# A change to a kernel

A Trainium2 kernel in Tile. Each change is traced through the code before it is run; then its result is given, and at the end why.

## The inputs

From the reference program:

~~~python
D_MODEL = 2048
BATCH = 1
SEQ = 256
DEPTH = 2
N_A_LAYERS = DEPTH // 2
N_B_LAYERS = DEPTH - N_A_LAYERS
CHUNK = 128
A_WIDTH = D_MODEL
A_GROUPS = 8
A_GROUP_DIM = A_WIDTH // A_GROUPS
HEAD_DIM = 64
N_Q_HEADS = D_MODEL // HEAD_DIM
N_KV_HEADS = 4
Q_PER_KV = N_Q_HEADS // N_KV_HEADS
WINDOW = 128
ROPE_THETA = 10000.0
D_FF = 4 * D_MODEL
LN_EPS = 1e-5
DEEPNORM_ALPHA = (2.0 * DEPTH) ** 0.25
DEEPNORM_BETA = (8.0 * DEPTH) ** -0.25
kernel_name = "yoco_sgu_swa_sink_deepnorm_trunk"
_drawn_inputs = setup_inputs
def setup_inputs(seed: int = 0) -> dict:
    key = jax.random.key(seed)
    ks = jax.random.split(key, 20)
    f32 = jnp.float32
    def nrm(k, shape, scale):
        return jax.random.normal(k, shape, f32) * scale
    x = jax.random.normal(ks[0], (BATCH, SEQ, D_MODEL), f32)
    a_w_in = nrm(ks[1], (N_A_LAYERS, D_MODEL, 2 * A_WIDTH), D_MODEL ** -0.5)
    a_b_in = nrm(ks[2], (N_A_LAYERS, 2 * A_WIDTH), 0.02)
    a_ln_v_g = 1.0 + nrm(ks[3], (N_A_LAYERS, A_WIDTH), 0.02)
    a_ln_v_b = nrm(ks[4], (N_A_LAYERS, A_WIDTH), 0.02)
    a_w_s = nrm(ks[5], (N_A_LAYERS, A_GROUPS, CHUNK, CHUNK), CHUNK ** -0.5)
    a_b_s = 1.0 + nrm(ks[6], (N_A_LAYERS, A_GROUPS, CHUNK), 0.1)
    a_w_out = nrm(ks[7], (N_A_LAYERS, A_WIDTH, D_MODEL), DEEPNORM_BETA * A_WIDTH ** -0.5)
    w_k = nrm(ks[8], (D_MODEL, N_KV_HEADS * HEAD_DIM), D_MODEL ** -0.5)
    w_v = nrm(ks[9], (D_MODEL, N_KV_HEADS * HEAD_DIM), DEEPNORM_BETA * D_MODEL ** -0.5)
    kv_w = jnp.concatenate([w_k, w_v], axis=-1)
    kv_b = nrm(ks[10], (2 * N_KV_HEADS * HEAD_DIM,), 0.02)
    b_w_q = nrm(ks[11], (N_B_LAYERS, D_MODEL, N_Q_HEADS * HEAD_DIM), D_MODEL ** -0.5)
    b_b_q = nrm(ks[12], (N_B_LAYERS, N_Q_HEADS * HEAD_DIM), 0.02)
    b_sinks = nrm(ks[13], (N_B_LAYERS, N_Q_HEADS), 1.0)
    b_w_o = nrm(ks[14], (N_B_LAYERS, N_Q_HEADS * HEAD_DIM, D_MODEL),
                DEEPNORM_BETA * (N_Q_HEADS * HEAD_DIM) ** -0.5)
    mlp_w_up = nrm(ks[15], (DEPTH, D_MODEL, D_FF), DEEPNORM_BETA * D_MODEL ** -0.5)
    mlp_w_down = nrm(ks[16], (DEPTH, D_FF, D_MODEL), DEEPNORM_BETA * D_FF ** -0.5)
    ln_g = 1.0 + nrm(ks[17], (DEPTH, 2, D_MODEL), 0.02)
    ln_b = nrm(ks[18], (DEPTH, 2, D_MODEL), 0.02)
    return {"x": x, "a_w_in": a_w_in, "a_b_in": a_b_in, "a_ln_v_g": a_ln_v_g,
            "a_ln_v_b": a_ln_v_b, "a_w_s": a_w_s, "a_b_s": a_b_s, "a_w_out": a_w_out,
            "kv_w": kv_w, "kv_b": kv_b, "b_w_q": b_w_q, "b_b_q": b_b_q,
            "b_sinks": b_sinks, "b_w_o": b_w_o, "mlp_w_up": mlp_w_up,
            "mlp_w_down": mlp_w_down, "ln_g": ln_g, "ln_b": ln_b}
def setup_inputs(seed=0):
    import zlib
    import numpy as np
    out = dict(_drawn_inputs(seed))
    spreads = {}
    factors = {'a_b_in': 8.0,
     'a_ln_v_g': 31.234,
     'a_ln_v_b': 31.882,
     'kv_b': 7.821,
     'b_b_q': 64.0,
     'b_sinks': 8.0,
     'a_b_s': 3.63,
     'b_w_q': 2.919}
    for name, (base, spread) in spreads.items():
        noise = np.random.default_rng([zlib.crc32(name.encode()), seed]).standard_normal(out[name].shape)
        drawn = base * np.exp(spread * noise) if base else spread * noise
        out[name] = __import__('jax').numpy.asarray(drawn.astype(out[name].dtype))
    for name, factor in factors.items():
        out[name] = (out[name] * factor).astype(out[name].dtype)
    return out
~~~

## The kernel

This version passes the check below. Parts that the changes do not touch are left out, as marked.

~~~python
from contextlib import ExitStack
from functools import partial
import numpy as np
import concourse.bass as bass
import concourse.tile as tile
from concourse import mybir
from concourse._compat import with_exitstack
from concourse.masks import make_identity
F32 = mybir.dt.float32
F32R = mybir.dt.float32r
AF = mybir.ActivationFunctionType
ALU = mybir.AluOpType
AX = mybir.AxisListType
P = 128
S = 256
NT = S // P
D = 2048
NK = D // P
DFF = 4 * D
CHUNKS = ((1024, 1),) * 7 + ((1024, 0),)
HD = 64
NQH = D // HD
NKV = 4
QPK = NQH // NKV
NG = 8
ALPHA = 4.0 ** 0.25
EPS = 1e-5
NEG = -3.0e38
TILE = 1024
RAW = 4
SLOTS = 5
EXTRA_SLOTS = 4
STATIONARY = (0, 7, 5, 4, 6, 2, 3)
HELD = (0, 2, 3, 4)
SCORES = (3, 5, 7)
FLIPS = (7, 9, 11)
VALUES = (9, 11, 13)
TAIL_LEAD = 6
TAIL_TURNS = (11, 12, 13, 13)
HEAD_LEAD = 8
HEAD_TURNS = (5, 7, 7, 8)
KV_TURNS = (4, 5, 6, 7)
def down_steps(groups, rounds):
    plain = [("plain", (n, i)) for n in range(2 * rounds, 4) for i in range(2 * groups)]
    if not rounds:
        return plain
    steps = []
    for part in (range(4), range(4, 7)):
        steps += [("strassen", (g, o)) for g in range(groups) for o in part]
    every = -(-len(steps) // len(plain))
    out = []
    for i, step in enumerate(steps):
        out.append(step)
        if (i + 1) % every == 0 and plain:
            out.append(plain.pop(0))
    return out + plain
class Weights:
    def __init__(self, tc, pool, wide, tiles, homes, operands):
        self.tc, self.nc, self.pool, self.wide = tc, tc.nc, pool, wide
        self.tiles, self.homes, self.operands = tiles, homes, operands
        self.others = []
        self.later = []
        self.borrowed, self.borrowed_from = [], 0
        self.raw, self.parts, self.held = {}, {}, []
        self.n_raw = self.n_split = self.n_used = 0
        self.free = {"w": SLOTS, "extra": 0}
        self.free_raw = RAW
        self.pairs = []
        self.extra, self.extra_end = None, 0
        self.in_order = False
    def lend(self, pool, end):
        self.extra, self.extra_end = pool, end
        self.free["extra"] = EXTRA_SLOTS
    def borrow(self, tile, first):
        self.borrowed, self.borrowed_from = [(tile[:, i, 0], tile[:, i, 1]) for i in range(4)], first
    def _place(self, n):
        if n >= self.borrowed_from and self.borrowed:
            return "borrowed", *self.borrowed.pop(0)
        for kind, pool, bufs in (("extra", self.extra, EXTRA_SLOTS), ("w", self.pool, SLOTS)):
            left = self.extra_end - n
            if self.free[kind] and (0 < left <= EXTRA_SLOTS or left > 2 * EXTRA_SLOTS
                                    if kind == "extra" else not 0 < left <= EXTRA_SLOTS):
                self.free[kind] -= 1
                return kind, *(pool.tile([P, TILE], F32R, tag=f"w_{part}", bufs=bufs, name=f"w_{part}")
                               for part in ("hi", "lo"))
        return None
    def ahead(self, n_split=None):
        nc = self.nc
        n_split = len(self.operands) if n_split is None else n_split
        while self.n_split < min(n_split, len(self.operands)):
            place = self._place(self.n_split)
            if place is None:
                break
            kind, hi, lo = place
# ... lines 95 to 109 left out
            self.n_split += 1
    def end(self, n):
        self.raw.pop(n)
        if self.homes[n] == "w":
            self.free_raw += 1
            return
        for pair in self.pairs:
            if n in pair[1]:
                pair[2].append(n)
        self.pairs = [pair for pair in self.pairs if len(pair[2]) < 2]
    def pieces(self, n):
        return [slice(0, TILE // 2), slice(TILE // 2, TILE)] if n == 0 else [slice(0, TILE)]
    def load(self, n):
        while self.n_raw < min(n, len(self.tiles)):
            if self.homes[self.n_raw] == "w":
# ... lines 125 to 127 left out
                raw = self.pool.tile([P, TILE], F32, tag="w_raw", bufs=RAW, name="w_raw")
            else:
                if not self.pairs or len(self.pairs[-1][1]) == 2:
                    if len(self.pairs) == 2:
                        break
                    self.pairs.append((self.wide.tile([P, 2, TILE], F32, tag="wide", name="w_wide"),
                                       [], []))
                pair, began, _ = self.pairs[-1]
                raw = pair[:, len(began)]
                began.append(self.n_raw)
            for s in self.pieces(self.n_raw):
                self.dma(raw[:, s], self.tiles[self.n_raw][:, s])
            self.raw[self.n_raw] = raw
            self.n_raw += 1
            if self.others:
                self.dma(*self.others.pop(0))
    def dma(self, out, in_):
        self.tc.keep_in_program_order(self.nc.sync.dma_start(out=out, in_=in_))
    def get(self, ahead=None):
        n = self.n_used
        self.n_used += 1
        self.ahead(None if ahead is None else n + 1 + ahead)
        self.load(len(self.tiles))
        for stages in self.later:
            stages.pop(0)()
        self.later[:] = [stages for stages in self.later if stages]
        hi, lo, kind = self.parts.pop(n)
        self.held.append(kind)
        return hi, lo
    def release(self):
        kind = self.held.pop(0)
        if kind != "borrowed":
            self.free[kind] += 1
@with_exitstack
def trunk(ctx: ExitStack, tc: tile.TileContext, t, out):
    nc = tc.nc
    const = ctx.enter_context(tc.tile_pool(name="const", bufs=1))
    wpool = ctx.enter_context(tc.tile_pool(name="wpool", bufs=1))
    big = ctx.enter_context(tc.tile_pool(name="big", bufs=1))
    bc = ctx.enter_context(tc.tile_pool(name="bc", bufs=2))
    work = ctx.enter_context(tc.tile_pool(name="work", bufs=2))
    small = ctx.enter_context(tc.tile_pool(name="small", bufs=2))
    psum = ctx.enter_context(tc.tile_pool(name="psum", bufs=2, space=bass.MemoryType.PSUM))
    tiles, homes, operands = [], [], []
    ends = {}
    def add_tiles(new):
        for w in new:
            tiles.append(w)
            homes.append("w")
            operands.append((len(tiles) - 1, None, (len(tiles) - 1,)))
    def add_down(width, rounds, down):
        groups = width // 512
        at = {}
        for kind, i in down_steps(groups, rounds):
            if kind == "plain":
                add_tiles([down.pop(0)])
                continue
            g, o = i
            for name in {0: ("B11",), 1: ("B22", "B12"), 5: ("B21",)}.get(o, ()):
                at[g, name] = len(tiles)
                tiles.append(down.pop(0))
                homes.append("wide" if name in ("B11", "B12") else "w")
            b11, b12, b22, b21 = (at.get((g, name)) for name in ("B11", "B12", "B22", "B21"))
            operands.append([(b11, None, ()),
                             (b22, (b11, b12), ()),
                             (b11, (b12, b22), ()),
                             (b12, (b11, b22), (b12, b22)),
                             (b11, None, ()),
                             (b21, (b11, b21), (b21,)),
                             (b11, None, (b11,))][o])
    def tiles_of(name):
        w = t[name]
        return [w[i] for i in range(w.shape[0])]
    for name in ("win_v", "win_u", "wout", "mlp0", "kv", "wq", "wo", "mlp1"):
        if name.startswith("mlp"):
            up, down = tiles_of("up" + name[3:]), tiles_of("down" + name[3:])
            for width, rounds in CHUNKS:
                n_up = width * D // (P * TILE)
                add_tiles(up[:n_up])
                del up[:n_up]
                add_down(width, rounds, down)
        else:
            some = tiles_of(name)
            if name == "wo":
                some = some[0:6] + some[8:14] + some[6:8] + some[14:]
            add_tiles(some)
        ends[name] = len(operands)
    weights = Weights(tc, wpool, bc, tiles, homes, operands)
    ident = const.tile([P, P], F32, name="ident")
    make_identity(nc, ident)
    half = const.tile([P, 1], F32, name="half")
    nc.gpsimd.memset(half, -0.5)
    warm = const.tile([P, 1], F32, name="warm")
    nc.scalar.activation(out=warm, in_=half, func=AF.Gelu)
    zeros = work.tile([P, 512], F32, tag="part", name="zeros")
    nc.vector.memset(zeros, 0.0)
    for n in range(2):
        ps = psum.tile([P, 512], F32, tag="aux", name="ps_w")
        nc.tensor.matmul(out=ps, lhsT=zeros[:, 0:P], rhs=zeros, start=True, stop=True)
    def load_wide(name):
        c = bc.tile([P, D], F32, tag="wide", name=f"b_{name}")
        for s in (slice(0, D // 2), slice(D // 2, D)):
            weights.others.append((c[:, s], t[name][:, s].partition_broadcast(P)))
        return c
    def high(dst_hi, src):
        nc.scalar.copy(out=dst_hi, in_=src)
    def low(dst_lo, src, dst_hi):
        nc.vector.tensor_tensor(out=dst_lo, in0=src, in1=dst_hi.bitcast(F32), op=ALU.subtract)
    def split(dst_hi, dst_lo, src):
        high(dst_hi, src)
        low(dst_lo, src, dst_hi)
    def by_halves(x):
        return lambda k, part, tok: x[:, k, part * S + tok * P:part * S + (tok + 1) * P]
    def by_pairs(x):
        return lambda k, part, tok: x[:, k // 2, part, k % 2 * NT + tok, :]
    def row_steps(stat, apart=None, nk=NK):
        if apart:
            ps = [psum.tile([P, 512], F32, tag=apart, name="ps_r") for tok in range(NT)]
        else:
            both = psum.tile([P, NT, 512], F32, tag="mm", name="ps_r")
            ps = [both[:, tok, :] for tok in range(NT)]
        def step(i, tok, hi, lo):
            for j in range(2):
                k = 2 * i + j
                wh, wl = hi[:, j * 512:(j + 1) * 512], lo[:, j * 512:(j + 1) * 512]
                xh, xl = (stat(k, part, tok) for part in range(2))
                first, last = k == 0, k == nk - 1
                nc.tensor.matmul(out=ps[tok], lhsT=xh, rhs=wh, start=first, stop=False)
                nc.tensor.matmul(out=ps[tok], lhsT=xh, rhs=wl, start=False, stop=False)
                nc.tensor.matmul(out=ps[tok], lhsT=xl, rhs=wh, start=False, stop=last)
        return ps, [partial(step, i) for i in range(nk // 2)]
    def rows_product(stat, nk=NK):
        ps, steps = row_steps(stat, nk=nk)
        for i, step in enumerate(steps):
            hi, lo = weights.get()
            for tok in range(NT):
                step(tok, hi, lo)
            weights.release()
        return ps
    def col_steps(stat, merged=None):
        if merged is None:
            ps = psum.tile([P, 2, 2 * S], F32, tag="mm", name="ps_c")
# ... lines 270 to 291 left out
                    def low():
                        if tok != 0:
                            nc.tensor.matmul(out=ps[:, b, 0:S], lhsT=lo[:, w], rhs=stat[:, k, 0:S],
                                             start=False, stop=False)
                    for half in ((low, high) if last else (high, low)):
                        half()
        return ps, [partial(step, i) for i in range(NK // 4)]
    def cols_product(stat, fillers=None, merged=None):
        ps, steps = col_steps(stat, merged)
        for i, step in enumerate(steps):
            hi, lo = weights.get()
            step(None, hi, lo)
            weights.release()
            if fillers is not None:
                fillers()
        return ps
    turns = []
    def skewed(steps, lead, done=None, turn_at=()):
        held = []
        for i in range(len(steps) + lead):
# ... lines 312 to 325 left out
    def gather_halves(ps, bias=None):
        part = work.tile([P, 2, S], F32, tag="part", name="part")
        if bias is None:
            nc.scalar.copy(out=part, in_=ps[:, :, S:])
        else:
            for b in range(2):
                nc.scalar.activation(out=part[:, b, :], in_=ps[:, b, S:], func=AF.Identity,
                                     bias=bias[:, b:b + 1])
        full = work.tile([P, 2, S], F32, tag="full", name="full")
        nc.vector.tensor_tensor(out=full, in0=ps[:, :, 0:S], in1=part, op=ALU.add)
        return full
    def stats_tile():
        return small.tile([P, NT, 4, 6], F32, tag="stats", name="stats")
    def moments(stats, tok):
        mv = small.tile([P, 2], F32, tag="mv", bufs=4, name="mv")
        nc.vector.bn_aggr(out=mv, in_=stats[:, tok])
        ve = small.tile([P, 1], F32, tag="ve", bufs=4, name="ve")
        nc.vector.tensor_scalar(out=ve, in0=mv[:, 1:2], scalar1=EPS, scalar2=None, op0=ALU.add)
        rstd = small.tile([P, 1], F32, tag="rstd", bufs=4, name="rstd")
        nc.gpsimd.tensor_tensor(out=rstd, in0=ve, in1=half, op=ALU.pow)
        return mv[:, 0:1], rstd
    def norm_rows(acc, stats, g, b, tok, done):
        mu, rstd = moments(stats, tok)
        for q in range(4):
            s = slice(q * 512, (q + 1) * 512)
            a = acc[:, tok, s]
            nc.vector.scalar_tensor_tensor(out=a, in0=a, scalar=mu, in1=g[:, s],
                                           op0=ALU.subtract, op1=ALU.mult)
            nc.vector.scalar_tensor_tensor(out=a, in0=a, scalar=rstd, in1=b[:, s],
                                           op0=ALU.mult, op1=ALU.add)
            done(q)
    def norm_transposed(acc, stats, g, b, xT, tok):
        def turn(q):
            pt = psum.tile([P, 4, P], F32, tag="aux", name="pt")
            for k in range(4):
                kk = slice((4 * q + k) * P, (4 * q + k + 1) * P)
                nc.tensor.transpose(out=pt[:, k, :], in_=acc[:, tok, kk], identity=ident)
            kk = slice(4 * q, 4 * q + 4)
            split(xT[:, kk, tok * P:(tok + 1) * P], xT[:, kk, S + tok * P:S + (tok + 1) * P], pt)
        norm_rows(acc, stats, g, b, tok, lambda q: turns.append(partial(turn, q)))
    def residual(acc, ps, n, stats, scale, toks=range(NT)):
        s = slice(n * 512, (n + 1) * 512)
        for tok in toks:
            nc.vector.scalar_tensor_tensor(out=acc[:, tok, s], in0=acc[:, tok, s], scalar=scale,
                                           in1=ps[tok], op0=ALU.mult, op1=ALU.add)
            if stats is not None:
                nc.vector.bn_stats(out=stats[:, tok, n, :], in_=acc[:, tok, s])
    def last_rows(x, stat, stats, scale, norm, norm_turns=True, ns=(3,), nk=NK):
        ps, steps = {}, []
        for n in ns:
            ps[n], some = row_steps(by_halves(stat), "mm" if n == 3 else "aux", nk)
            steps += some
        def done(i, tok):
            n = ns[i // (nk // 2)]
            if (i + 1) % (nk // 2):
                return
            weights.in_order = weights.in_order or n == ns[-1]
            residual(x, ps[n], n, stats, scale, [tok])
            if n == ns[-1]:
                norm(tok)
        skewed(steps, TAIL_LEAD, done, TAIL_TURNS if norm_turns else ())
    def borrow(tag, first):
        if first < len(operands):
            weights.borrow(big.tile([P, 4, 2, TILE], F32R, tag=tag, name="lent"), first)
    def strassen_steps(hT, groups, n, held, first, scale):
        own = {1: (0, 1, ALU.subtract), 5: (0, 0, ALU.add), 6: (1, 0, ALU.add)}
        banks = {}
        def evict(o, bank):
            if o in own:
                tok, c, op = own[o]
                a = x[:, tok, (n + c) * 512:(n + c + 1) * 512]
                nc.vector.scalar_tensor_tensor(out=a, in0=a, scalar=scale, in1=bank,
                                               op0=ALU.mult, op1=op)
            elif first:
                nc.scalar.copy(out=held[:, HELD.index(o), :], in_=bank)
            else:
                a = held[:, HELD.index(o), :]
                nc.vector.tensor_tensor(out=a, in0=bank, in1=a, op=ALU.add)
            if o == 6 and scale != 1.0:
                a = x[:, 1, (n + 1) * 512:(n + 2) * 512]
                nc.scalar.mul(out=a, in_=a, mul=scale)
        def step(g, o):
            if o not in banks:
                two = psum.tile([P, 2, 512], F32, tag="aux", name="ps_s")
                banks[o], banks[o + 1] = two[:, 0, :], two[:, 1, :]
            hi, lo = weights.get()
            for j in range(2):
                k = 2 * g + j
                wh, wl = hi[:, j * 512:(j + 1) * 512], lo[:, j * 512:(j + 1) * 512]
                xh, xl = (hT[:, k, part, STATIONARY[o], :] for part in range(2))
                start, stop = k == 0, k == 2 * groups - 1
                nc.tensor.matmul(out=banks[o], lhsT=xh, rhs=wh, start=start, stop=False)
                nc.tensor.matmul(out=banks[o], lhsT=xh, rhs=wl, start=False, stop=False)
                nc.tensor.matmul(out=banks[o], lhsT=xl, rhs=wh, start=False, stop=stop)
            weights.release()
            if g == groups - 1:
                evict(o, banks[o])
        return step
    def strassen_end(n, held):
        m1, m5, m7, m6 = (held[:, i, :] for i in range(4))
        (x11, x12), (x21, x22) = ([x[:, tok, (n + c) * 512:(n + c + 1) * 512] for c in range(2)]
                                  for tok in range(NT))
        for out, a, b, op in ((m6, m6, m1, ALU.subtract), (x11, x11, m1, ALU.add),
                              (x21, x21, m6, ALU.subtract), (x21, x21, m7, ALU.add),
                              (m5, m6, m5, ALU.subtract), (x12, x12, m5, ALU.add),
                              (x22, x22, m5, ALU.add), (x22, x22, m7, ALU.subtract)):
            yield partial(nc.vector.tensor_tensor, out=out, in0=a, in1=b, op=op)
    def mlp(x, xT, extra, norm, loads, tags, end):
        stats = stats_tile()
        x_tag, h_tag = tags
        held, ends = None, []
        for fc, (width, rounds) in enumerate(CHUNKS):
            last = fc == len(CHUNKS) - 1
            def act(c, ps):
                part = work.tile([P, 2, S], F32, tag="part", name="part")
                nc.scalar.copy(out=part, in_=ps[:, :, S:])
                full = work.tile([P, 2, S], F32, tag="full", name="full")
                def gather():
                    nc.vector.tensor_tensor(out=full, in0=ps[:, :, 0:S], in1=part, op=ALU.add)
                    if not rounds:
                        nc.vector.scalar_tensor_tensor(out=full, in0=full, scalar=0.0, in1=full,
                                                       op0=ALU.max, op1=ALU.mult)
                if not rounds:
                    hi, lo = (hT[:, 2 * c:2 * c + 2, i * S:(i + 1) * S] for i in range(2))
                    weights.later.append([gather, partial(high, hi, full), partial(low, lo, full, hi)])
                    return
                a = full.rearrange("p b (t q) -> p (b t) q", t=NT)
                his, los = ([hT[:, c, i, h:h + 4] for h in (0, 4)] for i in range(2))
                sums = []
                def square():
                    nc.scalar.activation(out=full, in_=full, func=AF.Relu)
                    nc.scalar.activation(out=full, in_=full, func=AF.Square)
                def add():
                    b = work.tile([P, 4, P], F32, tag="part", name="sums")
                    nc.vector.tensor_tensor(out=b[:, 0:2], in0=a[:, 0:4:3],
                                            in1=a[:, 1:2].to_broadcast([P, 2, P]), op=ALU.subtract)
                    nc.vector.tensor_tensor(out=b[:, 2], in0=a[:, 0], in1=b[:, 1], op=ALU.add)
                    nc.vector.tensor_tensor(out=b[:, 3], in0=b[:, 2], in1=a[:, 2], op=ALU.subtract)
                    high(his[0], a)
                    sums.append(b)
                def both():
                    high(his[1], sums[0])
                    low(los[0], a, his[0])
                    low(los[1], sums[0], his[1])
                weights.later.append([gather, square, add, both])
            c0 = 0
            if last:
                loads()
            if fc == 0:
                c0 = HEAD_LEAD // 4
                heads = [col_steps(xT) for _ in range(c0)]
                skewed([f for _, steps in heads for f in steps], HEAD_LEAD, turn_at=HEAD_TURNS)
            shape = [P, width // 256, 2, 8, P] if rounds else [P, NK, 2 * S]
            hT = big.tile(shape, F32R, tag=h_tag, name="hT")
            stat = by_pairs(hT) if rounds else by_halves(hT)
            scale = ALPHA if fc == 0 else 1.0
            with tc.manual_schedule(engines={mybir.EngineType.DVE, mybir.EngineType.Activation}):
                if fc == 0:
                    for c in range(c0):
                        act(c, heads[c][0])
                for c in range(c0, width // 256):
                    act(c, cols_product(xT))
                    for _ in range(-(-len(ends) // (width // 256 - c))):
                        ends.pop(0)()
                    if c == 2:
                        weights.in_order = False
                if last:
                    borrow(x_tag, end)
                strassen, rows = None, {}
                if rounds:
                    first = held is None
                    if first:
                        held = extra.tile([P, 4, 512], F32, name="held")
                    strassen = strassen_steps(hT, width // 512, 0, held, first, scale)
                for kind, i in down_steps(width // 512, rounds):
                    if kind == "strassen":
                        strassen(*i)
                        continue
                    n, i = i
                    if n >= 2 and last:
                        break
                    if n not in rows:
                        rows[n] = row_steps(stat, nk=width // P)
                    hi, lo = weights.get()
                    for tok in range(NT):
                        rows[n][1][i](tok, hi, lo)
                    weights.release()
                    if i == width // 256 - 1:
                        residual(x, rows[n][0], n, stats if last else None, scale)
                if rounds and not any(r for _, r in CHUNKS[fc + 1:]):
                    ends += strassen_end(0, held)
            if last:
                last_rows(x, hT, stats, scale, partial(norm, stats, hT), end < len(operands), (2, 3),
                          width // P)
    cos = const.tile([P, S], F32, name="cos")
    sin = const.tile([P, S], F32, name="sin")
    bk = const.tile([P, 2], F32, name="bk")
    bq = const.tile([P, NK], F32, name="bq")
    sink = const.tile([P, NQH], F32, name="sink")
    mask = const.tile([P, 2 * P], F32, name="mask")
# ... lines 526 to 530 left out
    x = big.tile([P, NT, D], F32, tag="xa", name="x")
    xT = big.tile([P, NK, 2 * S], F32R, tag="A", name="xT")
    with tc.tile_pool(name="gating", bufs=1) as gp:
        raw = gp.tile([P, NK, S], F32, tag="uT", name="raw")
        for q in range(8):
            for k in ([slice(0, 1), slice(1, 2)] if q == 0 else [slice(2 * q, 2 * q + 2)]):
                weights.dma(raw[:, k, :], t["xT"][:, k, :])
                if k.start == 0:
                    weights.load(1)
                split(xT[:, k, 0:S], xT[:, k, S:], raw[:, k, :])
            weights.ahead(q + 1)
            weights.load(q + 2)
        bv = gp.tile([P, NK, S], F32, tag="uT", name="bv").rearrange("p k s -> p (k s)")
        for n in range(4):
            s = slice(n * 512, (n + 1) * 512)
            weights.others.append((bv[:, s], t["b_in_v"][:, s].partition_broadcast(P)))
        bs = gp.tile([P, NG * P], F32, name="bs")
        wsT = gp.tile([P, NG, P], F32, name="wsT")
        lnv_g = bc.tile([P, D], F32, tag="wide", name="lnv_g")
        lnv_b = bc.tile([P, D], F32, tag="wide", name="lnv_b")
        bu = gp.tile([P, NK], F32, name="bu")
        weights.others.append((wsT, t["w_sT"]))
        for w, name in ((lnv_g, "lnv_g"), (lnv_b, "lnv_b")):
            for s in (slice(0, D // 2), slice(D // 2, D)):
                weights.others.append((w[:, s], t[name][:, s].partition_broadcast(P)))
        weights.others.append((bu, t["b_in_u"]))
        weights.others.append((bs, t["b_s"].partition_broadcast(P)))
        for b in range(NT):
            for s in (slice(0, D // 2), slice(D // 2, D)):
                weights.others.append((x[:, b, s], t["x"][b * P:(b + 1) * P, s]))
        weights.others += [(cos, t["cos"]), (sin, t["sin"]), (bk, t["b_k"]), (bq, t["b_q"]),
                           (sink, t["sinks"].partition_broadcast(P))]
        v = gp.tile([P, NT, D], F32, name="v")
        vstats = stats_tile()
        for n in range(4):
# ... lines 566 to 570 left out
            for tok in range(NT):
                tmp = work.tile([P, 512], F32, tag="part", name="tmp")
# ... lines 573 to 575 left out
        def norm_v():
            for tok in range(NT):
                mu, rstd = moments(vstats, tok)
                for q in range(4):
                    s = slice(q * 512, (q + 1) * 512)
                    nc.vector.scalar_tensor_tensor(out=v[:, tok, s], in0=v[:, tok, s], scalar=mu,
                                                   in1=lnv_g[:, s], op0=ALU.subtract, op1=ALU.mult)
                    nc.vector.scalar_tensor_tensor(out=v[:, tok, s], in0=v[:, tok, s], scalar=rstd,
                                                   in1=lnv_b[:, s], op0=ALU.mult, op1=ALU.add)
        uT = gp.tile([P, NK, S], F32, tag="uT", name="uT")
        yT = big.tile([P, NK, 2 * S], F32R, tag="B", name="yT")
        def gate(g):
            ps = psum.tile([P, 2, NT, P], F32, tag="aux", name="ps_g")
            for b in range(2):
                for c in range(NT):
                    d = (2 * g + b) * P
                    nc.tensor.matmul(out=ps[:, b, c, :], lhsT=v[:, c, d:d + P], rhs=wsT[:, g, :],
                                     start=True, stop=True)
            sg = work.tile([P, 2 * NT, P], F32, tag="part", name="sg")
            nc.vector.tensor_tensor(
                out=sg, in0=ps.rearrange("p b c i -> p (b c) i"),
                in1=bs[:, g * P:(g + 1) * P].unsqueeze(1).to_broadcast([P, 2 * NT, P]), op=ALU.add)
            y = work.tile([P, 2, S], F32, tag="full", name="y")
            nc.vector.tensor_tensor(out=y, in0=sg.rearrange("p (b c) i -> p b (c i)", b=2),
                                    in1=uT[:, 2 * g:2 * g + 2, :], op=ALU.mult)
            split(yT[:, 2 * g:2 * g + 2, 0:S], yT[:, 2 * g:2 * g + 2, S:], y)
        for c in range(NK // 2):
            ps = cols_product(xT)
            full = gather_halves(ps)
            for b in range(2):
                kk = 2 * c + b
                nc.scalar.activation(out=uT[:, kk, :], in_=full[:, b, :], func=AF.Gelu,
                                     bias=bu[:, kk:kk + 1])
            if c == 0:
# ... lines 610 to 613 left out
        gate(7)
    stats = stats_tile()
    g0, b0 = load_wide("ln_g00"), load_wide("ln_b00")
    with tc.tile_pool(name="extra0", bufs=1) as extra:
        weights.lend(extra, ends["mlp0"])
        borrow("A", ends["wout"])
        for n in range(3):
            residual(x, rows_product(by_halves(yT)), n, stats, ALPHA)
        last_rows(x, yT, stats, ALPHA, lambda tok: norm_transposed(x, stats, g0, b0, yT, tok))
        kept = []
        def norm(stats, hT, tok):
            kept[2:] = [hT]
            norm_transposed(x, stats, *kept, tok)
        mlp(x, yT, extra, norm, lambda: kept.extend((load_wide("ln_g01"), load_wide("ln_b01"))),
            ("B", "A"), ends["mlp0"])
        xT = kept[2]
    with tc.tile_pool(name="attn", bufs=2) as attn:
        def rope(full, scale):
            swap = attn.tile([P, 2, S], F32, tag="swap", bufs=1, name="swap")
            for q in range(4):
                src, dst = slice((q ^ 1) * 32, (q ^ 1) * 32 + 32), slice(q * 32, q * 32 + 32)
                if q % 2:
                    nc.vector.tensor_copy(out=swap[dst], in_=full[src])
                else:
                    nc.scalar.copy(out=swap[dst], in_=full[src])
            both = [P, 2, S]
            turned = attn.tile([P, 2, S], F32, tag="turned", bufs=1, name="turned")
            nc.vector.scalar_tensor_tensor(out=turned, in0=full, scalar=scale,
                                           in1=cos.unsqueeze(1).to_broadcast(both),
                                           op0=ALU.mult, op1=ALU.mult)
            nc.vector.tensor_tensor(out=swap, in0=swap, in1=sin.unsqueeze(1).to_broadcast(both),
                                    op=ALU.mult)
            nc.vector.scalar_tensor_tensor(out=turned, in0=swap, scalar=scale, in1=turned,
                                           op0=ALU.mult, op1=ALU.add)
            return turned
        psk, steps = col_steps(xT)
        psv = psum.tile([P, NT, 512], F32, tag="mm", name="ps_v")
        bvv = work.tile([P, 512], F32, tag="part", name="bvv")[:, 0:NKV * HD]
        nc.scalar.dma_start(out=bvv, in_=t["b_v"].partition_broadcast(P))
        def v_step(i, tok, hi, lo):
            for j in range(4):
                k = 4 * i + j
                wh, wl = hi[:, j * 256:(j + 1) * 256], lo[:, j * 256:(j + 1) * 256]
                o = psv[:, tok, 0:256]
                xh = xT[:, k, tok * P:(tok + 1) * P]
                xl = xT[:, k, S + tok * P:S + (tok + 1) * P]
                first, last = k == 0, k == NK - 1
                nc.tensor.matmul(out=o, lhsT=xh, rhs=wh, start=first, stop=False)
                nc.tensor.matmul(out=o, lhsT=xh, rhs=wl, start=False, stop=False)
                nc.tensor.matmul(out=o, lhsT=xl, rhs=wh, start=False, stop=last)
        skewed(steps + [partial(v_step, i) for i in range(NK // 4)], HEAD_LEAD, turn_at=KV_TURNS)
        weights.in_order = False
        kr = rope(gather_halves(psk, bk), 1.0)
        kT = attn.tile([P, 2, NKV, S], F32R, bufs=1, name="kT")
# ... lines 668 to 675 left out
        vv = work.tile([P, NT, NKV, HD], F32, tag="full", name="vv")
        nc.vector.tensor_tensor(out=vv.rearrange("p n g d -> p n (g d)"), in0=psv[:, :, 0:256],
                                in1=bvv.unsqueeze(1).to_broadcast([P, NT, NKV * HD]), op=ALU.add)
        vp = attn.tile([P, NT, NKV, 5, HD], F32R, bufs=1, name="vp")
# ... lines 680 to 683 left out
        nsink = small.tile([P, NQH], F32, bufs=1, name="nsink")
        nc.vector.tensor_scalar(out=nsink, in0=sink, scalar1=-1.0, scalar2=None, op0=ALU.mult)
        oT = big.tile([P, NK, 2 * S], F32R, tag="B", name="oT")
        def attention(g, qT):
            units = [(0, 0, 8, 1), (1, 0, 4, 2), (1, 4, 4, 2)]
            st = {}
            def scores(u):
                n, h0, nh, nb = units[u]
                sc = psum.tile([P, 1024], F32, tag="aux", name="sc")
# ... lines 693 to 699 left out
                p = attn.tile([P, nh, w], F32, tag="p", bufs=3, name="p")
# ... lines 701 to 705 left out
                top = small.tile([P, nh], F32, tag="top", bufs=3, name="top")
# ... lines 707 to 710 left out
                es = small.tile([P, nh], F32, tag="es", bufs=3, name="es")
                nc.vector.tensor_tensor(out=es.rearrange("p (r j) -> p r j", r=2), in0=sk, in1=top2,
                                        op=ALU.add)
                den = small.tile([P, nh], F32, tag="den", bufs=3, name="den")
# ... lines 715 to 718 left out
                rinv = small.tile([P, nh], F32, tag="rinv", bufs=3, name="rinv")
# ... lines 720 to 724 left out
            def flip(u):
                n, h0, nh, nb = units[u]
                p = st["p", u]
                ps = psum.tile([P, 8, P], F32, tag="aux", name="ps_p")
                for i in range(nh):
                    for b in range(nb):
                        nc.tensor.transpose(out=ps[:, i * nb + b, :], in_=p[:, i, b * P:(b + 1) * P],
                                            identity=ident)
                pT = bc.tile([P, 2, 8, P], F32R, tag="wide", name="pT")
                split(pT[:, 0], pT[:, 1], ps)
                st["pT", u] = pT
            def values(u):
# ... lines 737 to 739 left out
                ps = psum.tile([P, 512], F32, tag="aux", name="ps_o")[:, 0:w]
# ... lines 741 to 752 left out
        steps = []
        slot = 0
        def do_steps():
            nonlocal slot
            slot += 1
            for at, step in sorted((s for s in steps if s[0] <= slot), key=lambda s: s[0]):
                step()
            steps[:] = [s for s in steps if s[0] > slot]
        for g in range(NKV):
            qT = attn.tile([P, QPK, S], F32R, tag="qT", bufs=1, name="qT")
            for c in range(2):
                psq = psum.tile([P, 512], F32, tag="mm", name="ps_q")
                ps = cols_product(xT, do_steps, merged=psq)
                q = work.tile([P, 2, S], F32, tag="full", name="q")
                for b in range(2):
# ... lines 768 to 777 left out
            for these in attention(g, qT):
                steps += [(slot + at, step) for at, step in these.items()]
        stats = stats_tile()
        both = [row_steps(by_halves(oT)) for _ in range(2)]
        for n, tiles in ((0, range(6)), (1, range(6)), (0, range(6, 8)), (1, range(6, 8))):
            for i in tiles:
# ... lines 784 to 788 left out
    for n in range(2):
        residual(x, both[n][0], n, stats, ALPHA)
    g0, b0 = load_wide("ln_g10"), load_wide("ln_b10")
    extra = ctx.enter_context(tc.tile_pool(name="extra1", bufs=1))
    weights.lend(extra, ends["mlp1"])
    borrow("A", ends["wo"])
    residual(x, rows_product(by_halves(oT)), 2, stats, ALPHA)
    last_rows(x, oT, stats, ALPHA, lambda tok: norm_transposed(x, stats, g0, b0, oT, tok))
    wide = []
    def norm_out(stats, hT, tok):
        def store(q):
            s = slice(q * 512, (q + 1) * 512)
            nc.sync.dma_start(out=out[tok * P:(tok + 1) * P, s], in_=x[:, tok, s])
        norm_rows(x, stats, *wide, tok, store)
    mlp(x, oT, extra, norm_out, lambda: wide.extend((load_wide("ln_g11"), load_wide("ln_b11"))),
        ("B", "A"), ends["mlp1"])
def row_tiles(w):
    k, n = w.shape
    return w.reshape(k // 256, 2, P, n // 512, 512).transpose(3, 0, 2, 1, 4).reshape(-1, P, TILE)
def col_tiles(w):
    k, n = w.shape
    return w.reshape(k // 512, 4, P, n // 256, 256).transpose(3, 0, 2, 1, 4).reshape(-1, P, TILE)
def down_tiles(w):
    out, at = [], 0
    for width, rounds in CHUNKS:
        c = w[at:at + width].reshape(-1, P, 4, 512)
        at += width
        for kind, i in down_steps(width // 512, rounds):
            if kind == "plain":
                n, k = i
                out.append(c[2 * k:2 * k + 2, :, n])
                continue
            g, o = i
            for r, n in {0: ((0, 0),), 1: ((1, 1), (0, 1)), 5: ((1, 0),)}.get(o, ()):
                out.append(c[4 * g + r:4 * g + 4:2, :, n])
    return np.stack(out).transpose(0, 2, 1, 3).reshape(-1, P, TILE)
def by_partition(v):
    return v.reshape(-1, P).T
def tables():
    f32 = np.float32
    freq = f32(10000.0) ** (-np.arange(0, HD, 2, dtype=f32) / f32(HD))
    ang = np.arange(S, dtype=f32)[:, None] * freq[None, :]
    cos, sin = np.cos(ang).T, np.sin(ang).T
    return np.concatenate([cos] * 4).astype(f32), np.concatenate([-sin, sin] * 2).astype(f32)
def layout(i):
    a = {k: np.asarray(v) for k, v in i.items()}
    x = a["x"][0]
    d = {"x": x, "xT": x.reshape(S, NK, P).transpose(2, 1, 0)}
    d["win_v"], d["win_u"] = row_tiles(a["a_w_in"][0][:, D:]), col_tiles(a["a_w_in"][0][:, :D])
    d["wout"] = row_tiles(a["a_w_out"][0])
    kv, kb = a["kv_w"], NKV * HD
    d["kv"] = np.concatenate([col_tiles(kv[:, :kb]), col_tiles(kv[:, kb:])])
    d["wq"], d["wo"] = col_tiles(a["b_w_q"][0]), row_tiles(a["b_w_o"][0])
    for l in range(2):
        d[f"up{l}"] = col_tiles(a["mlp_w_up"][l])
        d[f"down{l}"] = down_tiles(a["mlp_w_down"][l])
    d["b_in_v"], d["b_in_u"] = a["a_b_in"][:, D:], by_partition(a["a_b_in"][0, :D])
    d["lnv_g"], d["lnv_b"] = a["a_ln_v_g"], a["a_ln_v_b"]
    d["b_s"] = a["a_b_s"].reshape(1, NG * P)
    d["w_sT"] = a["a_w_s"][0].transpose(2, 0, 1)
    g, b = a["ln_g"], a["ln_b"]
    for l in range(2):
# ... lines 851 to 857 left out
def kernel(**inputs):
    import concourse.bacc as bacc
    from concourse.bass_utils import run_bass_kernel_spmd
    arrays = layout(inputs)
    nc = bacc.Bacc("TRN2", target_bir_lowering=False, num_devices=1)
    t = {k: nc.dram_tensor(f"in_{k}", v.shape, mybir.dt.from_np(v.dtype), kind="ExternalInput").ap()
         for k, v in arrays.items()}
    out = nc.dram_tensor("out", (S, D), F32, kind="ExternalOutput").ap()
    with tile.TileContext(nc) as tc:
        trunk(tc, t, out)
    r = run_bass_kernel_spmd(nc, [{f"in_{k}": v for k, v in arrays.items()}], core_ids=[0])
    return r.results[0]["out"].reshape(1, S, D)
~~~

## The check

Each version is built for the chip and then run in the instruction-level simulator with its race detector on. The run must end, and the outputs must be finite and agree with the reference within bounds. A version can fail by a data race, a semaphore race, a deadlock, NaN or inf, wrong values, a read of memory that it has not written, or a refusal by the build. The simulator fills memory that was never written with NaN and refuses most reads of bytes that still belong to an earlier tile. Tile gives a tile its slot at its first write; tiles of one tag take their slots in the order in which the code first writes them, while other ready work may be reordered; a deadlock over slots is found when the kernel is built.

## Change 1, to the kernel above

~~~diff
--- before.py
+++ after.py
@@ -17,7 +17,7 @@
 D = 2048
 NK = D // P
 DFF = 4 * D
-CHUNKS = ((1024, 1),) * 7 + ((1024, 0),)
+CHUNKS = ((1024, 1),) * 7 + ((1024, 0),), ((1024, 1),) * 8
 HD = 64
 NQH = D // HD
 NKV = 4
@@ -40,13 +40,15 @@
 HEAD_LEAD = 8
 HEAD_TURNS = (5, 7, 7, 8)
 KV_TURNS = (4, 5, 6, 7)
-def down_steps(groups, rounds):
+def down_steps(groups, rounds, last):
     plain = [("plain", (n, i)) for n in range(2 * rounds, 4) for i in range(2 * groups)]
     if not rounds:
         return plain
     steps = []
     for part in (range(4), range(4, 7)):
         steps += [("strassen", (g, o)) for g in range(groups) for o in part]
+    if last:
+        return steps + plain
     every = -(-len(steps) // len(plain))
     out = []
     for i, step in enumerate(steps):
@@ -175,10 +177,10 @@
             tiles.append(w)
             homes.append("w")
             operands.append((len(tiles) - 1, None, (len(tiles) - 1,)))
-    def add_down(width, rounds, down):
+    def add_down(width, rounds, last, down):
         groups = width // 512
         at = {}
-        for kind, i in down_steps(groups, rounds):
+        for kind, i in down_steps(groups, rounds, last):
             if kind == "plain":
                 add_tiles([down.pop(0)])
                 continue
@@ -201,11 +203,11 @@
     for name in ("win_v", "win_u", "wout", "mlp0", "kv", "wq", "wo", "mlp1"):
         if name.startswith("mlp"):
             up, down = tiles_of("up" + name[3:]), tiles_of("down" + name[3:])
-            for width, rounds in CHUNKS:
+            for width, rounds in CHUNKS[int(name[3:])]:
                 n_up = width * D // (P * TILE)
                 add_tiles(up[:n_up])
                 del up[:n_up]
-                add_down(width, rounds, down)
+                add_down(width, rounds, not up, down)
         else:
             some = tiles_of(name)
             if name == "wo":
@@ -370,13 +372,18 @@
                                            in1=ps[tok], op0=ALU.mult, op1=ALU.add)
             if stats is not None:
                 nc.vector.bn_stats(out=stats[:, tok, n, :], in_=acc[:, tok, s])
-    def last_rows(x, stat, stats, scale, norm, norm_turns=True, ns=(3,), nk=NK):
+    def last_rows(x, stat, stats, scale, norm, norm_turns=True, ns=(3,), nk=NK, between=()):
         ps, steps = {}, []
+        between = list(between)
         for n in ns:
-            ps[n], some = row_steps(by_halves(stat), "mm" if n == 3 else "aux", nk)
+            ps[n], some = row_steps(stat, "mm" if n == 3 else "aux", nk)
             steps += some
         def done(i, tok):
             n = ns[i // (nk // 2)]
+            if tok == 0 and i >= 2:
+                for f in between[:2]:
+                    f()
+                del between[:2]
             if (i + 1) % (nk // 2):
                 return
             weights.in_order = weights.in_order or n == ns[-1]
@@ -421,7 +428,7 @@
             if g == groups - 1:
                 evict(o, banks[o])
         return step
-    def strassen_end(n, held):
+    def strassen_end(n, held, stats):
         m1, m5, m7, m6 = (held[:, i, :] for i in range(4))
         (x11, x12), (x21, x22) = ([x[:, tok, (n + c) * 512:(n + c + 1) * 512] for c in range(2)]
                                   for tok in range(NT))
@@ -430,12 +437,16 @@
                               (m5, m6, m5, ALU.subtract), (x12, x12, m5, ALU.add),
                               (x22, x22, m5, ALU.add), (x22, x22, m7, ALU.subtract)):
             yield partial(nc.vector.tensor_tensor, out=out, in0=a, in1=b, op=op)
-    def mlp(x, xT, extra, norm, loads, tags, end):
+            for full, (tok, c), end in ((x11, (0, 0), m1), (x12, (0, 1), m5), (x21, (1, 0), m7),
+                                        (x22, (1, 1), m7)):
+                if stats is not None and out is full and b is end:
+                    yield partial(nc.vector.bn_stats, out=stats[:, tok, n + c, :], in_=out)
+    def mlp(x, xT, extra, norm, loads, tags, end, chunks):
         stats = stats_tile()
         x_tag, h_tag = tags
         held, ends = None, []
-        for fc, (width, rounds) in enumerate(CHUNKS):
-            last = fc == len(CHUNKS) - 1
+        for fc, (width, rounds) in enumerate(chunks):
+            last = fc == len(chunks) - 1
             def act(c, ps):
                 part = work.tile([P, 2, S], F32, tag="part", name="part")
                 nc.scalar.copy(out=part, in_=ps[:, :, S:])
@@ -497,7 +508,7 @@
                     if first:
                         held = extra.tile([P, 4, 512], F32, name="held")
                     strassen = strassen_steps(hT, width // 512, 0, held, first, scale)
-                for kind, i in down_steps(width // 512, rounds):
+                for kind, i in down_steps(width // 512, rounds, last):
                     if kind == "strassen":
                         strassen(*i)
                         continue
@@ -512,11 +523,11 @@
                     weights.release()
                     if i == width // 256 - 1:
                         residual(x, rows[n][0], n, stats if last else None, scale)
-                if rounds and not any(r for _, r in CHUNKS[fc + 1:]):
-                    ends += strassen_end(0, held)
+                if rounds and not any(r for _, r in chunks[fc + 1:]):
+                    ends += strassen_end(0, held, stats if last else None)
             if last:
-                last_rows(x, hT, stats, scale, partial(norm, stats, hT), end < len(operands), (2, 3),
-                          width // P)
+                last_rows(x, stat, stats, scale, partial(norm, stats, hT), end < len(operands), (2, 3),
+                          width // P, ends)
     cos = const.tile([P, S], F32, name="cos")
     sin = const.tile([P, S], F32, name="sin")
     bk = const.tile([P, 2], F32, name="bk")
@@ -619,13 +630,14 @@
         borrow("A", ends["wout"])
         for n in range(3):
             residual(x, rows_product(by_halves(yT)), n, stats, ALPHA)
-        last_rows(x, yT, stats, ALPHA, lambda tok: norm_transposed(x, stats, g0, b0, yT, tok))
+        last_rows(x, by_halves(yT), stats, ALPHA,
+                  lambda tok: norm_transposed(x, stats, g0, b0, yT, tok))
         kept = []
         def norm(stats, hT, tok):
             kept[2:] = [hT]
             norm_transposed(x, stats, *kept, tok)
         mlp(x, yT, extra, norm, lambda: kept.extend((load_wide("ln_g01"), load_wide("ln_b01"))),
-            ("B", "A"), ends["mlp0"])
+            ("B", "A"), ends["mlp0"], CHUNKS[0])
         xT = kept[2]
     with tc.tile_pool(name="attn", bufs=2) as attn:
         def rope(full, scale):
@@ -793,7 +805,8 @@
     weights.lend(extra, ends["mlp1"])
     borrow("A", ends["wo"])
     residual(x, rows_product(by_halves(oT)), 2, stats, ALPHA)
-    last_rows(x, oT, stats, ALPHA, lambda tok: norm_transposed(x, stats, g0, b0, oT, tok))
+    last_rows(x, by_halves(oT), stats, ALPHA,
+              lambda tok: norm_transposed(x, stats, g0, b0, oT, tok))
     wide = []
     def norm_out(stats, hT, tok):
         def store(q):
@@ -801,19 +814,19 @@
             nc.sync.dma_start(out=out[tok * P:(tok + 1) * P, s], in_=x[:, tok, s])
         norm_rows(x, stats, *wide, tok, store)
     mlp(x, oT, extra, norm_out, lambda: wide.extend((load_wide("ln_g11"), load_wide("ln_b11"))),
-        ("B", "A"), ends["mlp1"])
+        ("B", "A"), ends["mlp1"], CHUNKS[1])
 def row_tiles(w):
     k, n = w.shape
     return w.reshape(k // 256, 2, P, n // 512, 512).transpose(3, 0, 2, 1, 4).reshape(-1, P, TILE)
 def col_tiles(w):
     k, n = w.shape
     return w.reshape(k // 512, 4, P, n // 256, 256).transpose(3, 0, 2, 1, 4).reshape(-1, P, TILE)
-def down_tiles(w):
+def down_tiles(w, chunks):
     out, at = [], 0
-    for width, rounds in CHUNKS:
+    for width, rounds in chunks:
         c = w[at:at + width].reshape(-1, P, 4, 512)
         at += width
-        for kind, i in down_steps(width // 512, rounds):
+        for kind, i in down_steps(width // 512, rounds, at == len(w)):
             if kind == "plain":
                 n, k = i
                 out.append(c[2 * k:2 * k + 2, :, n])
@@ -841,7 +854,7 @@
     d["wq"], d["wo"] = col_tiles(a["b_w_q"][0]), row_tiles(a["b_w_o"][0])
     for l in range(2):
         d[f"up{l}"] = col_tiles(a["mlp_w_up"][l])
-        d[f"down{l}"] = down_tiles(a["mlp_w_down"][l])
+        d[f"down{l}"] = down_tiles(a["mlp_w_down"][l], CHUNKS[l])
     d["b_in_v"], d["b_in_u"] = a["a_b_in"][:, D:], by_partition(a["a_b_in"][0, :D])
     d["lnv_g"], d["lnv_b"] = a["a_ln_v_g"], a["a_ln_v_b"]
     d["b_s"] = a["a_b_s"].reshape(1, NG * P)
~~~

### Trace

1. The hunks in order.
 - `CHUNKS` becomes a pair: MLP 0 keeps seven Strassen chunks and one plain chunk, MLP 1 gets eight Strassen chunks.
 - `down_steps` takes `last` and then puts all Strassen steps before the plain ones.
 - `add_down` passes `not up`, and the tile-building loop reads `CHUNKS[int(name[3:])]`.
 - `last_rows` takes a `stat` function and a `between` list, run two at a time in `done`.
 - `strassen_end` yields extra `bn_stats` into `stats[:, tok, n + c, :]`.
 - `mlp` takes `chunks` and passes `stat` and `ends` to `last_rows`; the callers follow.
 - `down_tiles` takes `chunks` and uses `at == len(w)`.
 The memory concerned is `hT` (tag `A`), PSUM `aux` and `mm`, `stats`, `held`, and the `wide` tag through `homes`.

2. Do host layout and kernel agree on tile order? `n_up = 1024*2048/(128*1024) = 16`, and `up` has 128 tiles, so after the eighth `del up[:n_up]` the list is empty and `not up` is true only there. In `down_tiles`, `at` reaches 8192 = `len(w)` on the eighth chunk only. Each Strassen chunk takes 4 tiles for each of 2 groups plus 8 plain tiles, 16 in all, and a plain chunk also takes 16. In `mlp`, `last` is the eighth chunk too. With `rounds` 0 the function returns before looking at `last`, so MLP 0 keeps its order. The three users agree.

3. The last Strassen order for `groups = 2`: (0,0..3), (1,0..3), (0,4..6), (1,4..6), then plain (2,0..3), (3,0..3). The loop breaks at the first plain step with `n >= 2`, after all 14 Strassen steps. `last_rows` with `ns=(2, 3)` and `nk=8` makes 4+4 steps. The remaining 8 operands match.

4. Is `hT` read through the right view? With rounds its shape is `[P, 4, 2, 8, P]`, 32768 bytes per partition, equal to `[P, 16, 512]` in F32R. `by_pairs` reads `x[:, k // 2, part, k % 2 * NT + tok, :]`, that is slots 0 to 3, which `his[0]` and `los[0]` write from `a` in `(b t)` order. The last `act` (c=3) queues four stages, and each `get` pops one: they run at gets one to four of the Strassen part, and group 1 first reads `hT` block 2 or 3 at get five. Every slot is written before its read.

5. Are all corrections applied before the norm? `strassen_end` gives 8 vector operations. The identity test `out is full and b is end` matches (x11, m1), (x21, m7), (x12, m5), (x22, m7) once each, each after the last update of that block, so 12 items. `done` drains two at tok 0 for i = 2 to 7: six trips, 12 items. At i = 7 the drain comes ahead of `residual` and `norm(0)`. The body of `skewed` is partly left out; provided it calls `done` for each step and tok in order, the statistics of columns 0 and 1 are complete. `bn_stats` reads SBUF float32 blocks of 512, as in `residual`. For MLP 0, `ends` is emptied 2,2,2,2 during its plain chunk, so `between` is empty.

6. PSUM. Strassen takes `aux` tiles of two banks for o = 0, 2, 4, 6 in that order; o = 4 needs the eviction of o = 0 and 1, done at (1,0) and (1,1), before (0,4). Then `last_rows` takes two `aux` tiles for n = 2 after the tiles of o = 4, 5 and 6 are evicted, and two `mm` tiles for n = 3. `aux` and `mm` each take 2 slots of 2 banks, 8 banks in all, which is the size the Trainium skill's PSUM page gives. No circle there.

7. Now the `wide` tag. `add_down` sets `homes.append("wide" if name in ("B11", "B12") else "w")`, and `load` fills such a tile from `self.wide.tile([P, 2, TILE], F32, tag="wide", ...)`, where `self.wide` is `bc`, opened with `bufs=2`. `load_wide` takes `bc.tile([P, D], F32, tag="wide", ...)`, the same tag and the same two slots. Who holds them in the last chunk of MLP 1?

8. At the start of the last chunk the unchanged lines `if last: loads()` call `load_wide` for `ln_g11` and `ln_b11`, which append four DMAs to `weights.others`. `load` issues one of these after each further weight tile. How far can `n_raw` already be? Split operands ahead are bounded by `SLOTS` 5 plus `EXTRA_SLOTS` 4; the borrowed pairs went to the first operands after `ends["wo"]`. Unsplit `w` tiles are bounded by `RAW` 4. So at most 13 tiles beyond the next operand are loaded, and the chunk begins with 16 up tiles before its first B11.

9. Hence the first half of g is written after up tile 13 at the latest, before that chunk's first B11. With at most 13 loaded, the second half follows tile 14 and b's first half follows tile 15, all ahead of B11 of group 0. So g and b take both `wide` slots first. Lines of `load` and `ahead` are partly left out, but the printed `others.pop(0)` after each tile fixes this order.

10. When are g and b released? Their only readers are in `norm_out`, through `norm_rows(x, stats, *wide, tok, store)`, called from `done` after all steps of `last_rows`. Before it come all 14 Strassen steps, whose results feed `x` and `stats`. Those steps need B11 and B12 of group 0 in a third `wide` tile, whose slot needs g or b released.

11. Could a milder order escape? Suppose b's write came after the first pair. Group 0's B11 is needed until (0,6), which follows (1,0..3), and group 1's B11 opens a second pair because the first holds two tiles. Both pairs must be alive together, so two slots are needed with g already holding one. Still a circle. Earlier chunks avoid it because no norm vectors are held then, and MLP 0's last chunk is plain, with no `wide` home.

12. Could the `extra1` pool or `borrow` help? `lend` serves only the split `w_hi`/`w_lo` tiles, and raw B11/B12 go to `wide` alone. `borrow(x_tag, end)` does nothing as `end` equals `len(operands)`. The circle stays.

13. Weighing: layout, views, the 12 corrections and PSUM close. The `wide` slots do not: g and b of the last norm wait for Strassen work which waits for their slots. It holds on every schedule, since first writes of a tag follow code order, and slot deadlocks are found while building. The forecast is a deadlock, ahead of any value being produced.

Verdict before the run: it deadlocks (chance of passing: 3 in 100).

### Result

The version deadlocked.

~~~text
DeadlockException: Deadlock detected!
Tile w_wide_16478 (needed by I-16479, InstDMACopy from kernel.py::147) is waiting for a slot of tag 'wide' of pool 'bc' (bufs=2); all of that tag's slots are held by b_ln_b11_16397, b_ln_g11_16396.
Tile ps_c_16706 (needed by I-16712, InstMatmult from kernel.py::292) is waiting for a slot of tag 'mm' of pool 'psum' (bufs=2); all of that tag's slots are held by ps_c_16499, ps_c_16606.
If the tiles on a line above must be live at the same time, raise bufs= for their tag or give some of them another tag.
  line 879, in kernel: with tile.TileContext(nc) as tc:
~~~

## Trying a fix

Steps 7 to 10 found this: `b_ln_g11_16396` and `b_ln_b11_16397` hold both slots of `wide`, bufs=2, and `w_wide_16478` waits for I-16479. The `mm` wait follows likely from it. The vectors need other memory; tag `B` frees after the last up product.

~~~diff
--- before.py
+++ after.py
@@ -481,5 +481,5 @@
                 weights.later.append([gather, square, add, both])
             c0 = 0
-            if last:
+            if last and not rounds:
                 loads()
             if fc == 0:
@@ -503,4 +503,6 @@
                 if last:
                     borrow(x_tag, end)
+                    if rounds:
+                        loads()
                 strassen, rows = None, {}
                 if rounds:
@@ -814,6 +816,11 @@
             nc.sync.dma_start(out=out[tok * P:(tok + 1) * P, s], in_=x[:, tok, s])
         norm_rows(x, stats, *wide, tok, store)
-    mlp(x, oT, extra, norm_out, lambda: wide.extend((load_wide("ln_g11"), load_wide("ln_b11"))),
-        ("B", "A"), ends["mlp1"], CHUNKS[1])
+    def loads_out():
+        c = big.tile([P, 2, D], F32, tag="B", name="b_out")
+        for i, name in enumerate(("ln_g11", "ln_b11")):
+            for s in (slice(0, D // 2), slice(D // 2, D)):
+                weights.dma(c[:, i, s], t[name][:, s].partition_broadcast(P))
+            wide.append(c[:, i, :])
+    mlp(x, oT, extra, norm_out, loads_out, ("B", "A"), ends["mlp1"], CHUNKS[1])
 def row_tiles(w):
     k, n = w.shape
~~~

The `wide` slots now serve only weight pairs in MLP 1's last chunk. Both vectors take 16 KiB of the 32 KiB slot `B`, whose last readers are up products already traced. Their four DMAs are issued directly, so later weight loads may queue behind them, but those products need only earlier loads, so no circle forms. The risk is a fault in the new Strassen tail that the deadlock hid, or a left-out line in `skewed`. Chance of passing: 85 in 100.

The patched version passed the check.

The run confirms that the build, values and race check pass with g and b in tag `B`; the patched version was not run on a chip. It cures the fault and keeps every Strassen chunk. It gives up overlapping these loads with the up products that read `B`. One reading is wrong: "`w_wide_16478` waits for I-16479"; I-16479 is the DMA that needs the tile. If MLP 0 ended in Strassen, `load_wide` would still put its vectors in `wide`, and the slots would have to be counted again; no run here tries that.

## Why change 1 failed

Tiles of one tag are first written in the order of the code, a rule stated in the check, so a slot taken by a tile whose readers come after the Strassen steps cannot serve those steps. Before change 1 the last chunk was plain and loaded no `wide` weights, which protected `if last:` / `loads()`. A new home for g and b keeps both `wide` slots for the weight pairs.

On a chip. The build stops while the instructions are being ordered, so no program exists and nothing reaches a chip.

The trace in hindsight. The forecast was right, and steps 7 to 10 decided it. Step 10 is loose: "called from `done` after all steps of `last_rows`". `done` calls `norm(tok)` per token block, so the first norm precedes the other block's last `done` call; the circle is unaffected, since all 14 Strassen steps still come first. Recounted and sound: 16 up tiles, at most 5 + 4 + 4 = 13 ahead, 12 entries in six trips, 32768 bytes. Steps 8 and 9 lean partly on left-out lines of `load` and `ahead`, step 5 on `skewed`; the failing run bears out the outcome of 8 and 9, and the patched version's pass agrees with step 5. Step 11's milder order was not run. Step 6 closes `mm`; the message lists it as waiting too, likely downstream, and the patched version passed without a change to `mm`.

To carry over. When a change gives a phase tiles from a tag that another load already uses, count the slots held from that load's first write to its last reader. If the new tiles are needed before that reader and the slots left over are too few for them, move the load behind them, add slots where there is room, or give the load other memory that is free by then. Check that something still issues its DMAs.
